# MoE dispatch rewritten from three-way bf16 splits to direct fp32 matmuls, with its scratch layout, constants and semaphores reworked

A Trainium2 kernel in raw Bass, reviewed for correctness before it was run.

## The reference

~~~python
import jax, jax.numpy as jnp
from jax import lax
import numpy as np
D_MODEL = 1024
BATCH = 1
SEQ = 256
DEPTH = 2
MEM_LEN = 256
HEAD_DIM = 64
POOL_WINDOWS = (2, 4, 8, 16)
POOL_WIDTH = D_MODEL // 4
POOL_GROUP = POOL_WIDTH // len(POOL_WINDOWS)
DSA_HEADS = 8
DSA_WIDTH = DSA_HEADS * HEAD_DIM
DSA_PATTERNS = ((128, 1), (512, 4), (2048, 16))
DSA_BLOCK = 128
MEM_HEADS = 4
MEM_WIDTH = MEM_HEADS * HEAD_DIM
MIX_WIDTH = POOL_WIDTH + DSA_WIDTH + MEM_WIDTH
IN_WIDTH = POOL_WIDTH + 3 * DSA_WIDTH + MEM_WIDTH
SPLITS = (POOL_WIDTH, POOL_WIDTH + DSA_WIDTH, POOL_WIDTH + 2 * DSA_WIDTH, POOL_WIDTH + 3 * DSA_WIDTH)
ROPE_THETA = 500000.0
ROT_DIM = HEAD_DIM // 4
N_EXPERTS = 64
TOP_K = 8
N_GROUPS = 8
TOPK_GROUPS = 4
D_EXPERT = 256
D_SHARED = 256
ROUTED_SCALE = 2.5
MOE_BLOCK = 128
LN_EPS = 1e-5
DEEPNORM_ALPHA = (2 * DEPTH) ** 0.25
DEEPNORM_BETA = (8 * DEPTH) ** -0.25
kernel_name = "hybrid_pool_dilated_mem_moe_deepnorm"
F32 = jnp.float32
def layer_norm(x, g, b):
    xf = x.astype(F32)
    mu = xf.mean(-1, keepdims=True)
    var = jnp.square(xf - mu).mean(-1, keepdims=True)
    return ((xf - mu) * lax.rsqrt(var + LN_EPS) * g.astype(F32) + b.astype(F32)).astype(x.dtype)
def rope_tables(S):
    pos = jnp.arange(S, dtype=F32)
    inv = ROPE_THETA ** (-jnp.arange(0, ROT_DIM, 2, dtype=F32) / ROT_DIM)
    ang = pos[:, None] * inv[None, :]
    return jnp.cos(ang), jnp.sin(ang)
def partial_rotary(x, cos, sin):
    half = ROT_DIM // 2
    xr = x[..., :ROT_DIM].astype(F32)
    x1, x2 = xr[..., :half], xr[..., half:]
    c, s = cos[None, :, None, :], sin[None, :, None, :]
    rot = jnp.concatenate([x1 * c - x2 * s, x2 * c + x1 * s], axis=-1).astype(x.dtype)
    return jnp.concatenate([rot, x[..., ROT_DIM:]], axis=-1)
def multiscale_pool(u, w_pool, pool_scale):
    B, S, _ = u.shape
    grp = u.astype(F32).reshape(B, S, len(POOL_WINDOWS), POOL_GROUP)
    csum = jnp.cumsum(grp, axis=1)
    t = jnp.arange(S)
    outs = []
    for g, w in enumerate(POOL_WINDOWS):
        cg = csum[:, :, g]
        lag = jnp.pad(cg, ((0, 0), (w, 0), (0, 0)))[:, :S]
        cnt = jnp.minimum(t + 1, w).astype(F32)[None, :, None]
        outs.append((cg - lag) / cnt - grp[:, :, g])
    pooled = jnp.stack(outs, axis=2).astype(u.dtype)
    mixed = jnp.einsum('bsgc,gcd->bsgd', pooled, w_pool)
    return mixed.reshape(B, S, POOL_WIDTH) * pool_scale
def dilated_window_branch(q, k, v, dilation, lookback):
    B, S, H, Dh = q.shape
    L = S // dilation
    nb = -(-L // DSA_BLOCK)
    Lp = nb * DSA_BLOCK
    def split(a):
        a = a.reshape(B, L, dilation, H, Dh)
        return jnp.pad(a, ((0, 0), (0, Lp - L), (0, 0), (0, 0), (0, 0)))
    def band(a):
        a = jnp.pad(split(a), ((0, 0), (DSA_BLOCK, 0), (0, 0), (0, 0), (0, 0)))
        a = a.reshape(B, nb + 1, DSA_BLOCK, dilation, H, Dh)
        return jnp.concatenate([a[:, :-1], a[:, 1:]], axis=2)
    qs = split(q).reshape(B, nb, DSA_BLOCK, dilation, H, Dh).astype(F32)
    kb, vb = band(k).astype(F32), band(v).astype(F32)
    s = jnp.einsum('bnqrhd,bnkrhd->bnrhqk', qs, kb) * (Dh ** -0.5)
    qi = jnp.arange(DSA_BLOCK)[:, None]
    kj = jnp.arange(2 * DSA_BLOCK)[None, :]
    diff = qi + DSA_BLOCK - kj
    key_row = (jnp.arange(nb)[:, None, None] - 1) * DSA_BLOCK + kj[None]
    valid = ((diff >= 0) & (diff <= lookback))[None] & (key_row >= 0)
    s = jnp.where(valid[None, :, None, None], s, -jnp.inf)
    m = s.max(-1, keepdims=True)
    p = jnp.exp(s - m)
    den = p.sum(-1, keepdims=True)
    o = jnp.einsum('bnrhqk,bnkrhd->bnqrhd', p / den, vb)
    lse = (m + jnp.log(den))[..., 0]
    o = o.reshape(B, Lp, dilation, H, Dh)[:, :L].reshape(B, S, H, Dh)
    lse = lse.transpose(0, 1, 4, 2, 3).reshape(B, Lp, dilation, H)[:, :L].reshape(B, S, H)
    return o, lse
def dilated_attention(q, k, v):
    outs, lses = [], []
    for window, dilation in DSA_PATTERNS:
        o, lse = dilated_window_branch(q, k, v, dilation, window // dilation)
        outs.append(o)
        lses.append(lse)
    wts = jax.nn.softmax(jnp.stack(lses, axis=0), axis=0)
    return jnp.einsum('pbsh,pbshd->bshd', wts, jnp.stack(outs, axis=0))
def memory_attention(q, k, v):
    s = jnp.einsum('bshd,bmhd->bhsm', q.astype(F32), k.astype(F32)) * (HEAD_DIM ** -0.5)
    p = jax.nn.softmax(s, axis=-1)
    return jnp.einsum('bhsm,bmhd->bshd', p, v.astype(F32))
def hybrid_mixer(x, mem, w_in, w_pool, pool_scale, w_mem_kv, w_out, cos, sin):
    B, S, _ = x.shape
    h = x @ w_in
    u, q, k, v, qm = jnp.split(h, list(SPLITS), axis=-1)
    heads = lambda a: a.reshape(a.shape[0], a.shape[1], -1, HEAD_DIM)
    q = partial_rotary(heads(q), cos, sin)
    k = partial_rotary(heads(k), cos, sin)
    y_pool = multiscale_pool(u, w_pool, pool_scale)
    y_dsa = dilated_attention(q, k, heads(v)).astype(x.dtype).reshape(B, S, DSA_WIDTH)
    km, vm = jnp.split(mem @ w_mem_kv, 2, axis=-1)
    y_mem = memory_attention(heads(qm), heads(km), heads(vm)).astype(x.dtype).reshape(B, S, MEM_WIDTH)
    return jnp.concatenate([y_pool, y_dsa, y_mem], axis=-1) @ w_out
def swiglu(x, wg, wu, wd):
    return (jax.nn.silu(x @ wg) * (x @ wu)) @ wd
def route(xf, w_router, router_bias):
    N = xf.shape[0]
    scores = jax.nn.sigmoid((xf @ w_router).astype(F32))
    biased = scores + router_bias.astype(F32)
    grp_score = lax.top_k(biased.reshape(N, N_GROUPS, -1), 2)[0].sum(-1)
    _, grp_idx = lax.top_k(grp_score, TOPK_GROUPS)
    grp_mask = jax.nn.one_hot(grp_idx, N_GROUPS, dtype=F32).sum(-2) > 0
    expert_mask = jnp.repeat(grp_mask, N_EXPERTS // N_GROUPS, axis=-1)
    _, top_idx = lax.top_k(jnp.where(expert_mask, biased, -jnp.inf), TOP_K)
    top_w = jnp.take_along_axis(scores, top_idx, axis=-1)
    top_w = top_w / top_w.sum(-1, keepdims=True) * ROUTED_SCALE
    return top_idx, top_w
def routed_experts(xf, top_idx, top_w, w_gate, w_up, w_down):
    N, D = xf.shape
    A = N * TOP_K
    e_flat = top_idx.reshape(A)
    tok_flat = jnp.repeat(jnp.arange(N, dtype=jnp.int32), TOP_K)
    order = jnp.argsort(e_flat)
    e_sorted, tok_sorted = e_flat[order], tok_flat[order]
    w_sorted = top_w.reshape(A)[order]
    counts = jnp.bincount(e_flat, length=N_EXPERTS)
    padded = (counts + MOE_BLOCK - 1) // MOE_BLOCK * MOE_BLOCK
    pend = jnp.cumsum(padded)
    pstart = pend - padded
    start = jnp.cumsum(counts) - counts
    dest = pstart[e_sorted] + jnp.arange(A) - start[e_sorted]
    n_blocks = -(-A // MOE_BLOCK) + N_EXPERTS
    rows_tok = jnp.zeros((n_blocks * MOE_BLOCK,), jnp.int32).at[dest].set(tok_sorted)
    block_e = jnp.minimum(jnp.searchsorted(pend, jnp.arange(n_blocks) * MOE_BLOCK, side='right'), N_EXPERTS - 1)
    xb = xf[rows_tok].reshape(n_blocks, MOE_BLOCK, D)
    def expert_block(args):
        xblk, e = args
        return swiglu(xblk, w_gate[e], w_up[e], w_down[e])
    yb = lax.map(expert_block, (xb, block_e)).reshape(n_blocks * MOE_BLOCK, D)
    contrib = yb[dest] * w_sorted[:, None].astype(yb.dtype)
    return jax.ops.segment_sum(contrib, tok_sorted, num_segments=N)
def moe_ffn(x, w_router, router_bias, w_gate, w_up, w_down, ws_gate, ws_up, ws_down):
    B, S, D = x.shape
    xf = x.reshape(B * S, D)
    top_idx, top_w = route(xf, w_router, router_bias)
    y = routed_experts(xf, top_idx, top_w, w_gate, w_up, w_down) + swiglu(xf, ws_gate, ws_up, ws_down)
    return y.reshape(B, S, D)
def setup_inputs(seed: int = 0) -> dict:
    key = jax.random.key(seed)
    ks = jax.random.split(key, 20)
    nrm = lambda k, shape, scale: jax.random.normal(k, shape, F32) * scale
    L, D, E = DEPTH, D_MODEL, N_EXPERTS
    return {
        "x": nrm(ks[0], (BATCH, SEQ, D), 1.0),
        "mem": nrm(ks[1], (BATCH, MEM_LEN, D), 1.0),
        "w_in": nrm(ks[2], (L, D, IN_WIDTH), D ** -0.5),
        "w_pool": nrm(ks[3], (L, len(POOL_WINDOWS), POOL_GROUP, POOL_GROUP), POOL_GROUP ** -0.5),
        "pool_scale": 1.0 + nrm(ks[4], (L, POOL_WIDTH), 0.1),
        "w_mem_kv": nrm(ks[5], (L, D, 2 * MEM_WIDTH), D ** -0.5),
        "w_out": nrm(ks[6], (L, MIX_WIDTH, D), MIX_WIDTH ** -0.5 * DEEPNORM_BETA),
        "ln1_g": 1.0 + nrm(ks[7], (L, D), 0.02),
        "ln1_b": nrm(ks[8], (L, D), 0.02),
        "w_router": nrm(ks[9], (L, D, E), D ** -0.5),
        "router_bias": nrm(ks[10], (L, E), 0.01),
        "w_gate": nrm(ks[11], (L, E, D, D_EXPERT), D ** -0.5),
        "w_up": nrm(ks[12], (L, E, D, D_EXPERT), D ** -0.5),
        "w_down": nrm(ks[13], (L, E, D_EXPERT, D), D_EXPERT ** -0.5 * DEEPNORM_BETA),
        "ws_gate": nrm(ks[14], (L, D, D_SHARED), D ** -0.5),
        "ws_up": nrm(ks[15], (L, D, D_SHARED), D ** -0.5),
        "ws_down": nrm(ks[16], (L, D_SHARED, D), D_SHARED ** -0.5 * DEEPNORM_BETA),
        "ln2_g": 1.0 + nrm(ks[17], (L, D), 0.02),
        "ln2_b": nrm(ks[18], (L, D), 0.02),
    }
def reference(x, mem, w_in, w_pool, pool_scale, w_mem_kv, w_out, ln1_g, ln1_b, w_router, router_bias,
              w_gate, w_up, w_down, ws_gate, ws_up, ws_down, ln2_g, ln2_b):
    cos, sin = rope_tables(x.shape[1])
    for l in range(DEPTH):
        mix = hybrid_mixer(x, mem, w_in[l], w_pool[l], pool_scale[l], w_mem_kv[l], w_out[l], cos, sin)
        x = layer_norm(DEEPNORM_ALPHA * x + mix, ln1_g[l], ln1_b[l])
        ffn = moe_ffn(x, w_router[l], router_bias[l], w_gate[l], w_up[l], w_down[l],
                      ws_gate[l], ws_up[l], ws_down[l])
        x = layer_norm(DEEPNORM_ALPHA * x + ffn, ln2_g[l], ln2_b[l])
    return x
_drawn_inputs = setup_inputs
def setup_inputs(seed=0):
    import zlib
    import numpy as np
    out = dict(_drawn_inputs(seed))
    spreads = {}
    factors = {}
    for name, (base, spread) in spreads.items():
        noise = np.random.default_rng([zlib.crc32(name.encode()), seed]).standard_normal(out[name].shape)
        drawn = base * np.exp(spread * noise) if base else spread * noise
        out[name] = __import__('jax').numpy.asarray(drawn.astype(out[name].dtype))
    for name, factor in factors.items():
        out[name] = (out[name] * factor).astype(out[name].dtype)
    return out
~~~

## The kernel before

This version passed the check below.

Parts that the change does not touch are left out, as marked.

~~~python
from contextlib import ExitStack
import numpy as np
import concourse.bass as bass
from concourse import mybir
F32 = mybir.dt.float32
BF16 = mybir.dt.bfloat16
I32 = mybir.dt.int32
ALU = mybir.AluOpType
ACT = mybir.ActivationFunctionType
AX = mybir.AxisListType
P = 128
DEPTH, D, S = 2, 1024, 256
NT = S // P
KD = D // P
HD = 64
DSA_HEADS, MEM_HEADS = 8, 4
SCALE = HD ** -0.5
WINDOWS = (2, 4, 8, 16)
PATTERNS = ((128, 1), (512, 4), (2048, 16))
ROT = HD // 4
POOL_W = D // 4
E, TOPK, GROUPS, TOP_GROUPS = 64, 8, 8, 4
F = 256
KF = F // P
SLOTS = 32
PAIRS = E // 2
SMALL_W = KD * E + E + 2 * HD + 2
SCRATCH = 9920
BLOCKS = PAIRS // 2
USES = [len(range(g, PAIRS, 3)) for g in range(3)]
ROUNDS = P // SLOTS
ROUTED_SCALE = 2.5
ALPHA = float((2 * DEPTH) ** 0.25)
EPS = 1e-5
BIG = 1e30
GONE = -3e38
CONSTS = {}
_at = 0
for _n, _w in (("ident", P), ("slot", SLOTS), ("tri", GROUPS * GROUPS),
               ("cos", S), ("sin", S), ("bias", 3 * P)):
    CONSTS[_n] = (_at, _at + _w)
    _at += _w
NCONST = _at
def constants():
# ... lines 45 to 47 left out
    i, j = np.arange(P)[:, None], np.arange(P)[None]
    put("ident", i == j)
    put("slot", np.arange(SLOTS)[None])
    g = np.arange(GROUPS)
# ... lines 52 to 77 left out
ROTATE = list(range(32))
ROTATE[0:ROT] = [d + ROT // 2 for d in range(ROT // 2)] + list(range(ROT // 2))
HEAD_PAIRS = (DSA_HEADS + MEM_HEADS) // 2
DSA_PAIRS = DSA_HEADS // 2
# ... lines 82 to 94 left out
BANK_OF, ORDER = {}, {}
# ... lines 96 to 101 left out
CHUNKS = ["kv", "q", "k", "v", "uqm", "wo0", "wo1", "sgu", "sd"]
LAST_USE = ["vm", "raw1", "raw3", "v1", "qm", "wo2", "wo3", "sh1", "acc3"]
W_CHUNK = KD * 512
def build(nc, x, xt, memt, dense, shared_dn, small_w, ln1_g, ln1_b, w_gu, w_dn, ln2_g, ln2_b,
          consts, before_ones, pool_mat, out):
    with ExitStack() as ctx:
        def sb(name, shape, dt=F32):
            return ctx.enter_context(nc.sbuf_tensor(name, shape, dt))
        def sem(name):
            return ctx.enter_context(nc.semaphore(name))
        bank = [ctx.enter_context(nc.psum_tensor(f"bank{i}", [P, 512], F32)) for i in range(8)]
        acc = bank[0:4]
        G, H, Y = bank[4], bank[5], bank[6:8]
        slots = sb("slots", [P, 3, 3 * W_CHUNK])
        xs = sb("xs", [P, NT, D])
        xT = sb("xT", [P, KD, S])
        cst = sb("cst", [P, NCONST])
        r8 = sb("r8", [P, 2048])
        small = sb("small", [P, 76])
        identb = sb("identb", [P, P], BF16)
        bo = sb("bo", [P, P])
        sw = sb("sw", [P, SMALL_W])
        power = sb("power", [P, 1])
        scratch = sb("scratch", [P, SCRATCH])
        off = [0]
        def part(n, dt=F32):
            v = scratch[:, off[0]:off[0] + n]
            off[0] += n
            assert off[0] <= SCRATCH, off[0]
            return v if dt == F32 else v.bitcast(dt)
        qkT = part(8 * S).rearrange("p (c s) -> p c s", s=S)
        vv = part(NT * 512).rearrange("p (t n) -> p t n", t=NT)
# ... lines 134 to 139 left out
        raw = part(2 * 512).rearrange("p (b n) -> p b n", b=2)
        off[0] -= 2 * 512
        probs = [part(2 * 3 * P).rearrange("p (h n) -> p h n", h=2) for _ in range(2)]
        probs += [qkT[:, 4 * c:4 * c + 4, :].rearrange("p (h c) s -> p h (c s)", h=2) for c in range(2)]
        pT = part(2 * 512).rearrange("p (h n) -> p h n", h=2)
        rt = pT[:, 0, :]
        memT = [mixT, xT[:]]
        def prob_of(c):
            return probs[c % 2] if c < DSA_PAIRS else probs[2 + c - DSA_PAIRS]
        off[0] = 0
        xsp = part(NT * 3 * D // 2, BF16).rearrange("p (t s d) -> p t s d", t=NT, s=3)
        xres = part(NT * D).rearrange("p (t d) -> p t d", t=NT)
        yres = xres[:, 0, :]
        off[0] -= D
        xg_odd = part(KD * 2 * P)
        ysp = part(3 * D // 2, BF16).rearrange("p (s d) -> p s d", s=3)
        hh = part(2 * F).rearrange("p (t n) -> p t n", t=NT)
        hT = part(2 * F)
        sg = part(2 * F).rearrange("p (t n) -> p t n", t=NT)
        sel = part(2 * NT * P // 2, BF16).rearrange("p (b t c) -> p b t c", b=2, t=NT)
        selT = part(2 * P // 2, BF16).rearrange("p (b s) -> p b s", b=2)
        pos = part(NT * E)
        w3 = part(NT * E * 3 // 2, BF16).rearrange("p (t e s) -> p t e s", t=NT, s=3)
        off[0] = NT * 3 * D // 2 + D + KD * 2 * P
        sig = part(NT * E)
        biased = part(NT * E)
        masked = part(NT * E)
        chosen = part(NT * E)
        wts = part(NT * E)
        wres = part(NT * E)
        chosenb = part(NT * E // 2, BF16)
        g8 = part(NT * GROUPS * 8)
        gs = part(NT * GROUPS)
        cmp1 = part(GROUPS * GROUPS)
        cmp2 = part(GROUPS * GROUPS)
        rank = part(NT * GROUPS)
        gneg = part(NT * GROUPS)
        top = part(NT * 8)
        assert off[0] <= NT * 3 * D // 2 + D + KD * 2 * P + 3 * D // 2
        counts_i = sb("counts_i", [P, 1], I32)
        xg = [v.rearrange("p (k r e s) -> p k r e s", k=KD, r=2, e=2)
              for v in (xT[:].rearrange("p k s -> p (k s)"), xg_odd)]
        GU = [slots[:, i, 0:2 * W_CHUNK].rearrange("p (e j k n) -> p e j k n", e=2, j=2, k=KD) for i in range(3)]
        DN = [slots[:, i, 2 * W_CHUNK:].rearrange("p (e k n) -> p e k n", e=2, k=KF) for i in range(3)]
        region = [slots[:, 2, i * W_CHUNK:(i + 1) * W_CHUNK] for i in range(3)]
        W = [r.rearrange("p (k n) -> p k n", k=KD) for r in region]
        wr = sw[:, 0:KD * E].rearrange("p (k e) -> p k e", k=KD)
        rb = sw[:, KD * E:KD * E + E]
# ... lines 188 to 191 left out
        def cc(name):
            return cst[:, CONSTS[name][0]:CONSTS[name][1]]
        ident = cc("ident")
        pool_sb = r8[:].rearrange("p (t g s) -> p t g s", t=NT, g=len(WINDOWS))
        lng, lnb = r8[:, 0:D], r8[:, D:2 * D]
# ... lines 197 to 203 left out
        wsum = small[:, 62:64]
        wrec = small[:, 64:66]
        wslot = small[:, 66:68]
        cntf = small[:, 68:69]
        unread = small[:, 69:70]
        varp = small[:, 70:72]
        full = [sem(f"bank{i}_full") for i in range(8)]
        read = [sem(f"bank{i}_read") for i in range(8)]
        const_in = sem("const_in")
        carried = sem("carried")
        x_in = sem("x_in")
        setup_done = sem("setup_done")
        small_in = sem("small_in")
        pool_in = sem("pool_in")
        ln_in = sem("ln_in")
        chunk_in = [[sem(f"chunk_in{i}_{h}") for h in range(2)] for i in range(3)]
        memt_in = [sem(f"memt_in{h}") for h in range(2)]
        xt_in = sem("xt_in")
        x_ready = sem("x_ready")
        qk_sb = sem("qk_sb")
        negm_rd = sem("negm_rd")
        exp_rd = sem("exp_rd")
        p_rd = sem("p_rd")
        var_rd = sem("var_rd")
        varp_rd = sem("varp_rd")
        rstd_rd = sem("rstd_rd")
        power_set = sem("power_set")
        chosen_rd = sem("chosen_rd")
        route_rd = sem("route_rd")
        w3_rd = sem("w3_rd")
        split_hi = sem("split_hi")
        split_rs = sem("split_rs")
        split_rd = sem("split_rd")
        ssilu = sem("ssilu")
        dve_link = sem("dve_link")
        out_done = sem("out_done")
        class Pass:
            def __init__(self, tag):
                self.sel_rd = sem(f"{tag}_sel_rd")
                self.g_full = sem(f"{tag}_g_full")
                self.g_sb = sem(f"{tag}_g_sb")
                self.selT_ps = sem(f"{tag}_selT_ps")
# ... lines 246 to 262 left out
        def stand_alone(eng):
            eng.sem_inc(carried, 1)
        def x_at(l, i, t):
            return x_ready, 4 * l + 2 * i + t + 2
        def x_before(l):
# ... lines 268 to 307 left out
        def _(sp):
# ... lines 309 to 342 left out
            for l in range(DEPTH):
# ... lines 344 to 356 left out
                if l == 0:
                    sp.dma_start(cst[:], consts).then_inc(const_in, 16)
                    sp.dma_start(bo[:], before_ones).then_inc(const_in, 16)
                else:
                    sp.wait_ge(main.y_full, 2 * last + 2)
# ... lines 362 to 366 left out
                if l == 0:
                    sp.dma_start(xs[:], x[0].rearrange("(t p) d -> p t d", p=P)).then_inc(x_in, 16)
                else:
                    sp.wait_ge(*x_before(l))
# ... lines 371 to 381 left out
                chunk(l, 8)
                sp.wait_ge(*x_at(l, 0, NT - 1))
                norms(l, ln2_g, ln2_b)
                sp.wait_ge(*full_at(l, "sh1"))
# ... lines 386 to 394 left out
            for t in range(NT):
                sp.wait_ge(*x_at(DEPTH - 1, 1, t))
                sp.dma_start(out[0, t * P:(t + 1) * P, :], xs[:, t, :]).then_inc(out_done, 16)
            sp.wait_ge(out_done, 16 * NT)
        @block.tensor
        def _(pe):
# ... lines 401 to 403 left out
            def filled(l, name, ins):
                ins.then_inc(full[BANK_OF[name]], 1)
            def chunk_wait(l, c, halves=(0, 1)):
                for h in halves:
                    pe.wait_ge(chunk_in[c % 3][h], 48 * l + 16 * (c // 3) + 16)
            def gather(ps, B, quarter, buf, to=G):
                for kk in range(2):
                    k = 2 * quarter + kk
                    for t in range(NT):
                        for s in range(3):
                            m = pe.matmul(to[:].rearrange("p (k x t c) -> p k x t c", k=2, x=4, t=NT)[:, kk, :, t, :],
                                          xsp[:, t, s, k::KD], sel[:, buf, t, :].rearrange("p (x c) -> p x c", x=4),
                                          start=s == 0, stop=s == 2)
                m.then_inc(ps.g_full, 1)
            def turn_sel(ps, q):
                if ps is not main:
                    stand_alone(pe)
                gb = G[:].bitcast(BF16)
                half = sel[:, q // 2 % 2, :, 64 * (q % 2):64 * (q % 2) + 64]
                for t in range(NT):
                    pe.transpose(gb[64 * t:64 * t + 64, 0:P], half[:, t, :], identb[:])
                for t in range(NT):
                    wq = w3[:, t].rearrange("p (r e) s -> p r (e s)", e=2)
                    m = pe.matmul(G[64 * t:64 * t + 64, 256:262], half[:, t, :], wq[:, q, :],
                                  start=True, stop=True)
                m.then_inc(ps.selT_ps, 1)
            def combine(ps, n, b):
                pe.wait_ge(ps.lo_rd, 2 * n + 2)
                for half in range(2):
                    for s in range(3):
                        for t in range(NT):
                            m = pe.matmul(acc[2 * t + half][:, :], selT[64 * t:64 * t + 64, b, :],
                                          ysp[64 * t:64 * t + 64, s, half * 512:(half + 1) * 512],
                                          start=False, stop=False, skip_group_check=True)
                m.then_inc(ps.comb, 1)
            def shared_turn(l):
                o = fill(l, "shT")
                for t in range(NT):
                    pe.wait_ge(*read_at(l, f"sh{t}"))
                    for kc in range(KF):
                        m = pe.transpose(o[:, (2 * t + kc) * P:(2 * t + kc + 1) * P], hh[:, t, kc::KF], ident)
                filled(l, "shT", m)
            def shared_down(l):
# ... lines 447 to 449 left out
                for t in range(NT):
                    for half in range(2):
                        name = f"acc{2 * t + half}"
                        o = fill(l, name)
                        for kc in range(KF):
                            m = pe.matmul(o[:, :], hT[:, (2 * t + kc) * P:(2 * t + kc + 1) * P],
                                          wd[:, kc, half * 512:(half + 1) * 512],
                                          start=kc == 0, stop=kc == KF - 1, skip_group_check=True)
                        filled(l, name, m)
            def run(ps, l, turn, round_):
                base = turn * PAIRS
                first_block = turn * BLOCKS
                first_fill = turn * 4 * BLOCKS
                pe.wait_ge(ps.sel_rd, first_block + 1)
                for f in range(4):
                    gather(ps, first_block, f, 0, bank[4 + f])
                pe.wait_ge(ps.g_sb, first_fill + 1)
                if round_ is None:
                    pe.wait_ge(w3_rd, l + 1)
                turn_sel(ps, 0)
                def body(n, q, g, b, use, first, last):
                    B, j = q // 2, q % 2
                    filling = B + 1 < BLOCKS
                    fills = first_fill + 4 * B + 4 + 2 * j
                    if j == 0:
                        pe.wait_ge(ps.g_sb, first_fill + 4 * B + 4)
                    pe.wait_ge(ps.w_in[0][g], (turn * USES[g] + use) * 16 + 16)
                    if not first:
# ... lines 478 to 520 left out
            for l in range(DEPTH):
# ... lines 522 to 607 left out
                def project(i, ks):
# ... lines 609 to 614 left out
                    for k in ks:
                        pe.wait_ge(*read_at(l, "pmix" if k < 2 else f"o{k - 2}"))
                        first = not any(j == i for j, _ in begun)
                        begun.add((i, k))
# ... lines 619 to 649 left out
                def outputs(c):
# ... lines 651 to 653 left out
                    if c < DSA_PAIRS:
                        for t, a, z, at in ((0, 0, S, 0), (1, P, S, S)):
                            for h in range(2):
                                u = 2 * c + h
                                m = pe.matmul(o[64 * h:64 * h + 64, a:z], vv[:, t, 64 * u:64 * u + 64], pT[:, h, at:at + z - a],
                                              start=t == 0, stop=t == 1)
                    else:
                        for t in range(2):
                            for h in range(2):
                                u = 2 * (c - DSA_PAIRS) + h
                                m = pe.matmul(o[64 * h:64 * h + 64, 0:S], vm[:, t, 64 * u:64 * u + 64], pT[:, h, t * S:(t + 1) * S],
                                              start=t == 0, stop=t == 1)
                    filled(l, f"o{c}", m)
                pe.wait_ge(qk_sb, 4 * l + 3)
                scores(0)
                values(0)
                scores(1)
                values(1)
                if l == 0:
                    pe.wait_ge(setup_done, 1)
                turn_probs(0)
                pe.wait_ge(qk_sb, 4 * l + 4)
                scores(2)
                pool_inputs(0)
                for name in ("v0", "v1"):
                    pe.wait_ge(*read_at(l, name))
                outputs(0)
                turn_probs(1)
                scores(3)
# ... lines 683 to 712 left out
                def turn_tile(t):
                    pe.wait_ge(*x_at(l, 0, t))
                    for j in range(2):
                        name = f"xTb{2 * t + j}"
# ... lines 717 to 748 left out
                pe.wait_ge(chosen_rd, 2 * l + 2)
                ch = [chosenb[:, t * E:(t + 1) * E] for t in range(NT)]
                for t in range(NT):
                    pe.matmul(o[:, t * E:(t + 1) * E], beforeb, ch[t], start=True, stop=True)
                for t in range(NT):
                    m = pe.matmul(o[:, (NT + t) * E:(NT + t + 1) * E], onesb, ch[t], start=True, stop=True)
                filled(l, "cum", m)
                shared_turn(l)
                shared_down(l)
                pe.wait_ge(split_rd, 2 * l + 2)
                run(main, l, l, None)
                branch(pe, l, within)
        @block.scalar
        def _(act):
            def copy(out_, in_, **kw):
                return act.activation(out_, in_, ACT.Copy, **kw)
            def take(l, name):
                act.wait_ge(*full_at(l, name))
                return bank[BANK_OF[name]]
            def evac(l, name, dst):
                copy(dst, take(l, name)[:, :]).then_inc(read[BANK_OF[name]], 1)
            def run(ps, l, turn, round_):
                base = turn * PAIRS
                first_fill = turn * 4 * BLOCKS
                def g_quarter(B, quarter, src=G):
                    act.wait_ge(ps.g_full, first_fill + 4 * B + quarter + 1)
                    dst = xg[B % 2][:, 2 * quarter:2 * quarter + 2].rearrange("p k r e s -> p (k r e s)")
                    copy(dst, src[:, :]).then_inc(ps.g_sb, 1)
                for f in range(4):
                    g_quarter(0, f, bank[4 + f])
                def body(n, q, g, b, use, first, last):
                    act.wait_ge(ps.h_full, n + 1)
                    act.activation(sg[:, 0, :], H[:, 0:F], ACT.Silu).then_inc(ps.silu_rd, 1)
                    if q // 2 + 1 < BLOCKS:
                        for f in range(2):
                            g_quarter(q // 2 + 1, 2 * (q % 2) + f)
                    act.wait_ge(ps.selT_sb, n + 1)
                    for half in range(2):
                        act.wait_ge(ps.y_full, 2 * n + half + 1)
                        copy(ysp[:, 0, half * 512:(half + 1) * 512], Y[half][:, :], scale=wslot[:, b:b + 1])\
                            .then_inc(ps.hi_rd, 1)
                    for half in range(2):
                        act.wait_ge(ps.res_rd, 2 * n + half + 1)
                        copy(ysp[:, 1, half * 512:(half + 1) * 512], yres[:, half * 512:(half + 1) * 512])\
                            .then_inc(ps.mid_rd, 1)
# ... lines 794 to 798 left out
            for l in range(DEPTH):
                begin(act, l, within)
                if l == 0:
                    act.wait_ge(power_set, 1)
                prepare(ACT.Exp)
                evac(l, "kmT", kmT.rearrange("p k s -> p (k s)"))
# ... lines 805 to 810 left out
                for i in range(4):
                    if i >= 2:
                        act.wait_ge(qk_sb, 4 * l + i - 1)
                    evac(l, f"raw{i}", raw[:, i % 2, :])
                def exps(c):
                    i = c % 2
                    for h in range(2):
                        u = 2 * c + h
                        act.wait_ge(negm_rd, 2 * HEAD_PAIRS * l + u + 1)
                        for t in range(NT):
                            if c < DSA_PAIRS:
# ... lines 822 to 826 left out
                            m = act.activation(prob_of(c)[:, h, a:z], src, ACT.Exp, bias=negm[i][:, 2 * h + t:2 * h + t + 1],
                                               scale=SCALE, accum_out=den[i][:, 2 * h + t:2 * h + t + 1])
                        m.then_inc(*((exp_rd, 1) if c < DSA_PAIRS else (read[BANK_OF[f"s{u}"]], 1)))
                def turned(c):
                    w = 3 * P if c < DSA_PAIRS else 4 * P
                    if c:
                        act.wait_ge(*full_at(l, f"o{c - 1}"))
                    for h in range(2):
                        name = f"pT{2 * c + h}"
                        s_ = take(l, name)
                        copy(pT[:, h, 0:w], s_[:, 0:w]).then_inc(read[BANK_OF[name]], 1)
                def heads_out(c):
                    name = f"o{c}"
                    copy(mixT[:, 2 + c, :], take(l, name)[:, 0:S]).then_inc(read[BANK_OF[name]], 1)
                exps(0)
                evac(l, "v0", vv[:, 0, :])
# ... lines 843 to 853 left out
                heads_out(2)
                turned(3)
                heads_out(3)
                exps(4)
                turned(4)
                exps(5)
                heads_out(4)
                turned(5)
                heads_out(5)
                def split(t, part):
                    if part == 0:
                        act.wait_ge(*x_at(l, 0, t))
                        copy(xsp[:, t, 0, :], xs[:, t, :]).then_inc(split_hi, 1)
                    else:
                        act.wait_ge(split_rs, 2 * l + t + 1)
                        copy(xsp[:, t, 1, :], xres[:, t, :]).then_inc(split_hi, 1)
                def turned_tile(t):
                    for j in range(2):
                        name = f"xTb{2 * t + j}"
                        copy(xT[:, 4 * j:4 * j + 4, t * P:(t + 1) * P],
                             take(l, name)[:, :].rearrange("p (k s) -> p k s", k=4)).then_inc(read[BANK_OF[name]], 1)
                def exp_logits(t):
                    name = f"logit{t}"
                    act.activation(sig[:, t * E:(t + 1) * E], take(l, name)[:, 0:E], ACT.Exp, scale=-1.0)\
                        .then_inc(read[BANK_OF[name]], 1)
                def shared_silu(t):
                    act.wait_ge(*full_at(l, f"sh{t}"))
                    act.activation(sg[:, t, :], bank[BANK_OF[f"sh{t}"]][:, 0:F], ACT.Silu).then_inc(ssilu, 1)
                turned_tile(0)
                split(0, 0)
                exp_logits(0)
                turned_tile(1)
                split(1, 0)
                exp_logits(1)
                prepare(ACT.Silu)
                split(0, 1)
                shared_silu(0)
                shared_silu(1)
                evac(l, "shT", hT)
                split(1, 1)
                run(main, l, l, None)
                branch(act, l, within)
        @block.vector
        def _(dve):
            dve.memset(small[:], 0.0)
            dve.memset(power[:], -0.5).then_inc(power_set, 1)
            for s_ in [*read, x_ready]:
                dve.sem_inc(s_, 1)
            dve.wait_ge(const_in, 32)
            dve.tensor_copy(identb[:], ident).then_inc(setup_done, 1)
            links = [0]
            def link(ins):
                links[0] += 1
                ins.then_inc(dve_link, 1)
                dve.wait_ge(dve_link, links[0])
            def take(l, name):
                dve.wait_ge(*full_at(l, name))
                return bank[BANK_OF[name]]
            def evac(l, name, dst):
                dve.tensor_copy(dst, take(l, name)[:, :]).then_inc(read[BANK_OF[name]], 1)
            def residual_stats(l, i, t, names):
                for h in range(2):
                    v = xs[:, t, h * 512:(h + 1) * 512]
                    dve.scalar_tensor_tensor(v, v, ALPHA, take(l, names[h])[:, :], ALU.mult, ALU.add)\
                        .then_inc(read[BANK_OF[names[h]]], 1)
                for h in range(2):
                    dve.wait_ge(*read_at(l, names[h]))
                    m = dve.bn_stats(stats[:, t, h, :], xs[:, t, h * 512:(h + 1) * 512])
                link(m)
                dve.bn_aggr(mv[:, t, :], stats[:, t, :, :]).then_inc(var_rd, 1)
            def normalised(l, i, t):
                dve.wait_ge(rstd_rd, 4 * l + 2 * i + t + 1)
                dve.wait_ge(ln_in, 64 * l + 32 * i + 32)
                v = xs[:, t, :]
                link(dve.scalar_tensor_tensor(v, v, mv[:, t, 0:1], lng, ALU.subtract, ALU.mult))
                dve.scalar_tensor_tensor(v, v, rstd[:, t:t + 1], lnb, ALU.mult, ALU.add).then_inc(x_ready, 1)
            def split_residual(l, t):
                dve.wait_ge(split_hi, 4 * l + t + 1)
                dve.tensor_tensor(xres[:, t, :], xs[:, t, :], xsp[:, t, 0, :], ALU.subtract).then_inc(split_rs, 1)
            def split_last(l, t):
                dve.wait_ge(split_hi, 4 * l + 2 + t + 1)
                dve.tensor_tensor(xsp[:, t, 2, :], xres[:, t, :], xsp[:, t, 1, :], ALU.subtract).then_inc(split_rd, 1)
            def weights(l, t):
                def tile(v, n=E):
                    return v[:, t * n:(t + 1) * n]
                chosen_, sig_, wts_, wres_ = map(tile, (chosen, sig, wts, wres))
                link(dve.tensor_tensor_reduce(wts_, chosen_, sig_, 1.0, 0.0, ALU.mult, ALU.add, wsum[:, t:t + 1]))
                link(dve.reciprocal(wrec[:, t:t + 1], wsum[:, t:t + 1]))
                link(dve.tensor_scalar(wts_, wts_, wrec[:, t:t + 1], ROUTED_SCALE, ALU.mult, ALU.mult))
                part3 = [w3[:, t, :, s_] for s_ in range(3)]
                link(dve.tensor_copy(part3[0], wts_))
                link(dve.tensor_tensor(wres_, wts_, part3[0], ALU.subtract))
                link(dve.tensor_copy(part3[1], wres_))
                m = dve.tensor_tensor(part3[2], wres_, part3[1], ALU.subtract)
                if t == NT - 1:
                    m.then_inc(w3_rd, 1)
            def count_slots(l):
                dve.wait_ge(*read_at(l, "cum"))
                dve.tensor_copy(counts_i[:], cntf).then_inc(route_rd, 1)
            def run(ps, l, turn, round_):
                base = turn * PAIRS
                if round_ is not None:
                    dve.tensor_scalar(pos, pos, -float(SLOTS), None, ALU.add).then_inc(ps.pos_rd, 1)
                    dve.wait_ge(ps.pos_rd, round_ + 1)
                slots = cc("slot").unsqueeze(1).to_broadcast([P, 4, SLOTS])
                posv = pos.rearrange("p (t e) -> p t e", t=NT)
                def build_sel(B):
                    for t in range(NT):
                        m = dve.tensor_tensor(sel[:, B % 2, t, :].rearrange("p (e c) -> p e c", e=4), slots,
                                              posv[:, t, 4 * B:4 * B + 4].unsqueeze(2).to_broadcast([P, 4, SLOTS]), ALU.is_equal)
                    m.then_inc(ps.sel_rd, 1)
                def take_selT(n, b):
                    dve.wait_ge(ps.selT_ps, n + 1)
                    dve.tensor_copy(selT[:, b, :], G[:].bitcast(BF16)[:, 0:P])
                    for t in range(NT):
                        for e in range(2):
                            r0 = 64 * t + 32 * e
                            m = dve.tensor_reduce(wslot[r0:r0 + 32, b:b + 1], G[r0:r0 + 32, 256 + 3 * e:259 + 3 * e],
                                                  AX.X, ALU.add)
                    m.then_inc(ps.selT_sb, 1)
                build_sel(0)
                if round_ is None:
                    split_residual(l, 1)
                    split_last(l, 0)
                    split_last(l, 1)
                    weights(l, 0)
                    weights(l, 1)
                    count_slots(l)
                take_selT(base, 0)
                def body(n, q, g, b, use, first, last):
                    if q % 2 == 0 and q // 2 + 1 < BLOCKS:
                        if not first:
                            dve.wait_ge(ps.selT_ps, n)
                        build_sel(q // 2 + 1)
                    dve.wait_ge(ps.silu_rd, n + 1)
                    dve.tensor_tensor(hh[:, 0, :], sg[:, 0, :], H[:, F:2 * F], ALU.mult).then_inc(ps.h_rd, 1)
                    dve.wait_ge(ps.hT_ps, n + 1)
                    dve.tensor_copy(hT[:, 0:F], H[:, 0:F]).then_inc(ps.hT_sb, 1)
# ... lines 992 to 994 left out
                    for half in range(2):
                        dve.wait_ge(ps.hi_rd, 2 * n + half + 1)
                        dve.scalar_tensor_tensor(yres[:, half * 512:(half + 1) * 512], Y[half][:, :], wslot[:, b:b + 1],
                                                 ysp[:, 0, half * 512:(half + 1) * 512], ALU.mult, ALU.subtract)\
                            .then_inc(ps.res_rd, 1)
                    if not last:
                        take_selT(n + 1, 1 - b)
                    for half in range(2):
                        dve.wait_ge(ps.mid_rd, 2 * n + half + 1)
                        dve.tensor_tensor(ysp[:, 2, half * 512:(half + 1) * 512], yres[:, half * 512:(half + 1) * 512],
                                          ysp[:, 1, half * 512:(half + 1) * 512], ALU.subtract).then_inc(ps.lo_rd, 1)
                pairs_of_pass(base, body, 0, (lambda: load_count(dve, l)) if round_ is None else None)
                if round_ is not None:
# ... lines 1008 to 1016 left out
            for l in range(DEPTH):
# ... lines 1018 to 1025 left out
                for i in range(4):
# ... lines 1027 to 1033 left out
                    link(dve.tensor_tensor(rt2, rt2, sin2, ALU.mult))
                    dve.tensor_tensor(dst, dst, rt2, ALU.add).then_inc(qk_sb, 1)
                def pool_scaled():
                    dve.wait_ge(small_in, 16 * l + 16)
# ... lines 1038 to 1041 left out
                def maxima(c):
# ... lines 1043 to 1046 left out
                    for h in range(2):
# ... lines 1048 to 1056 left out
                        else:
                            link(dve.tensor_reduce(mx_, o[:, :].rearrange("p (t s) -> p t s", t=NT), AX.X, ALU.max))
                        dve.tensor_scalar(negm[i][:, 2 * h:2 * h + 2], mx_, -SCALE, None, ALU.mult).then_inc(negm_rd, 1)
                def normalise(c):
                    i = c % 2
                    cuts = ((0, 0, P), (1, P, 3 * P)) if c < DSA_PAIRS else ((0, 0, S), (1, S, 2 * S))
                    for h in range(2):
# ... lines 1064 to 1070 left out
                        for t, a, z in cuts:
                            m = dve.tensor_scalar(prob_of(c)[:, h, a:z], prob_of(c)[:, h, a:z], r_[:, t:t + 1], None, ALU.mult)
                        m.then_inc(p_rd, 1)
                maxima(0)
# ... lines 1075 to 1082 left out
                maxima(4)
                pool_scaled()
                normalise(4)
                maxima(5)
                normalise(5)
                if l == 0:
                    dve.wait_ge(x_in, 16)
                residual_stats(l, 0, 0, ("wo0", "wo1"))
                normalised(l, 0, 0)
                split_residual(l, 0)
                def choose(t):
                    def tile(v, n=E):
                        return v[:, t * n:(t + 1) * n]
                    sig_, biased_, masked_, chosen_ = map(tile, (sig, biased, masked, chosen))
                    g8_, gs_, rank_, gneg_ = tile(g8, GROUPS * 8), tile(gs, GROUPS), tile(rank, GROUPS), tile(gneg, GROUPS)
                    dve.wait_ge(*read_at(l, f"logit{t}"))
                    link(dve.tensor_scalar(sig_, sig_, 1.0, None, ALU.add))
                    link(dve.reciprocal(sig_, sig_))
                    link(dve.tensor_tensor(biased_, sig_, rb, ALU.add))
                    stand_alone(dve)
                    for j in range(GROUPS):
                        m = dve.max(g8_[:, 8 * j:8 * j + 8], biased_[:, 8 * j:8 * j + 8])
                    link(m)
                    g8v = g8_.rearrange("p (j k) -> p j k", k=8)
                    link(dve.tensor_tensor(gs_, g8v[:, :, 0], g8v[:, :, 1], ALU.add))
                    other = gs_.unsqueeze(1).to_broadcast([P, GROUPS, GROUPS])
                    own = gs_.unsqueeze(2).to_broadcast([P, GROUPS, GROUPS])
# ... lines 1110 to 1112 left out
                    link(dve.tensor_tensor(c2, other, own, ALU.is_equal))
                    link(dve.tensor_tensor(cmp2, cmp2, cc("tri"), ALU.mult))
                    link(dve.tensor_tensor(cmp1, cmp1, cmp2, ALU.add))
                    link(dve.tensor_reduce(rank_, c1, AX.X, ALU.add))
# ... lines 1117 to 1126 left out
                    link(dve.tensor_scalar(chosen_, chosen_, GONE / 2, None, ALU.is_lt))
                    dve.tensor_copy(tile(chosenb), chosen_).then_inc(chosen_rd, 1)
                def expert_outputs(t):
                    dve.wait_ge(ssilu, 2 * l + t + 1)
# ... lines 1131 to 1140 left out
                link(dve.scalar_tensor_tensor(pos, o[:, 0:NT * E], 1.0, chosen, ALU.add, ALU.mult))
                dve.tensor_reduce(cntf, o[:, NT * E:2 * NT * E], AX.X, ALU.max).then_inc(read[BANK_OF["cum"]], 1)
                link(dve.tensor_scalar(pos, pos, -1.0, None, ALU.add))
                run(main, l, l, None)
# ... lines 1145 to 1147 left out
        def _(pool):
            for l in range(DEPTH):
                for i in range(2):
                    for t in range(NT):
                        n = 4 * l + 2 * i + t + 1
                        pool.wait_ge(var_rd, n)
                        pool.tensor_scalar(varp[:, t:t + 1], mv[:, t, 1:2], EPS, None, ALU.add).then_inc(varp_rd, 1)
                        pool.wait_ge(varp_rd, n)
                        pool.tensor_tensor(rstd[:, t:t + 1], varp[:, t:t + 1], power[:, 0:1], ALU.pow).then_inc(rstd_rd, 1)
def kernel(**inputs):
# ... lines 1158 to 1185 left out
    for name, v in given.items():
        v = np.ascontiguousarray(v)
        arrays[f"in_{name}"] = v
        args.append(nc.dram_tensor(f"in_{name}", v.shape, mybir.dt.from_np(v.dtype), kind="ExternalInput").ap())
    args.append(nc.dram_tensor("out_x", (1, S, D), F32, kind="ExternalOutput").ap())
# ... lines 1191 to 1194 left out
~~~

## The change

The expert gather used to multiply three bf16 pieces of the activations by a bf16 selection matrix. This version feeds the fp32 activations `xs` and an fp32 `sel` straight to the PE. The selection transpose becomes an fp32 matmul against `ident`, and the slot weights come from one fp32 matmul with `wts`. That removes the split work on ScalarE and VectorE, along with `xsp`, `xres`, `w3`, `identb` and their semaphores, and it shrinks the scratch area.

~~~diff
--- before.py
+++ after.py
@@ -24,9 +24,9 @@
 KF = F // P
 SLOTS = 32
 PAIRS = E // 2
 SMALL_W = KD * E + E + 2 * HD + 2
-SCRATCH = 9920
+SCRATCH = 9728
 BLOCKS = PAIRS // 2
 USES = [len(range(g, PAIRS, 3)) for g in range(3)]
 ROUNDS = P // SLOTS
 ROUTED_SCALE = 2.5
@@ -117,9 +117,8 @@
         xT = sb("xT", [P, KD, S])
         cst = sb("cst", [P, NCONST])
         r8 = sb("r8", [P, 2048])
         small = sb("small", [P, 76])
-        identb = sb("identb", [P, P], BF16)
         bo = sb("bo", [P, P])
         sw = sb("sw", [P, SMALL_W])
         power = sb("power", [P, 1])
         scratch = sb("scratch", [P, SCRATCH])
@@ -146,37 +145,33 @@
         memT = [mixT, xT[:]]
         def prob_of(c):
             return probs[c % 2] if c < DSA_PAIRS else probs[2 + c - DSA_PAIRS]
         off[0] = 0
-        xsp = part(NT * 3 * D // 2, BF16).rearrange("p (t s d) -> p t s d", t=NT, s=3)
-        xres = part(NT * D).rearrange("p (t d) -> p t d", t=NT)
-        yres = xres[:, 0, :]
-        off[0] -= D
+        yres = part(D)
+        sel = part(2 * NT * P).rearrange("p (b t c) -> p b t c", b=2, t=NT)
+        off[0] += 4 * D - D - 2 * NT * P
         xg_odd = part(KD * 2 * P)
         ysp = part(3 * D // 2, BF16).rearrange("p (s d) -> p s d", s=3)
         hh = part(2 * F).rearrange("p (t n) -> p t n", t=NT)
         hT = part(2 * F)
         sg = part(2 * F).rearrange("p (t n) -> p t n", t=NT)
-        sel = part(2 * NT * P // 2, BF16).rearrange("p (b t c) -> p b t c", b=2, t=NT)
         selT = part(2 * P // 2, BF16).rearrange("p (b s) -> p b s", b=2)
         pos = part(NT * E)
-        w3 = part(NT * E * 3 // 2, BF16).rearrange("p (t e s) -> p t e s", t=NT, s=3)
-        off[0] = NT * 3 * D // 2 + D + KD * 2 * P
+        wts = part(NT * E)
+        off[0] = 4 * D + KD * 2 * P
         sig = part(NT * E)
         biased = part(NT * E)
         masked = part(NT * E)
         chosen = part(NT * E)
-        wts = part(NT * E)
-        wres = part(NT * E)
         chosenb = part(NT * E // 2, BF16)
         g8 = part(NT * GROUPS * 8)
         gs = part(NT * GROUPS)
         cmp1 = part(GROUPS * GROUPS)
         cmp2 = part(GROUPS * GROUPS)
         rank = part(NT * GROUPS)
         gneg = part(NT * GROUPS)
         top = part(NT * 8)
-        assert off[0] <= NT * 3 * D // 2 + D + KD * 2 * P + 3 * D // 2
+        assert off[0] <= 4 * D + KD * 2 * P + 3 * D // 2
         counts_i = sb("counts_i", [P, 1], I32)
         xg = [v.rearrange("p (k r e s) -> p k r e s", k=KD, r=2, e=2)
               for v in (xT[:].rearrange("p k s -> p (k s)"), xg_odd)]
         GU = [slots[:, i, 0:2 * W_CHUNK].rearrange("p (e j k n) -> p e j k n", e=2, j=2, k=KD) for i in range(3)]
@@ -211,9 +206,8 @@
         read = [sem(f"bank{i}_read") for i in range(8)]
         const_in = sem("const_in")
         carried = sem("carried")
         x_in = sem("x_in")
-        setup_done = sem("setup_done")
         small_in = sem("small_in")
         pool_in = sem("pool_in")
         ln_in = sem("ln_in")
         chunk_in = [[sem(f"chunk_in{i}_{h}") for h in range(2)] for i in range(3)]
@@ -229,12 +223,9 @@
         rstd_rd = sem("rstd_rd")
         power_set = sem("power_set")
         chosen_rd = sem("chosen_rd")
         route_rd = sem("route_rd")
-        w3_rd = sem("w3_rd")
-        split_hi = sem("split_hi")
-        split_rs = sem("split_rs")
-        split_rd = sem("split_rd")
+        weights_rd = sem("weights_rd")
         ssilu = sem("ssilu")
         dve_link = sem("dve_link")
         out_done = sem("out_done")
         class Pass:
@@ -409,23 +400,19 @@
             def gather(ps, B, quarter, buf, to=G):
                 for kk in range(2):
                     k = 2 * quarter + kk
                     for t in range(NT):
-                        for s in range(3):
-                            m = pe.matmul(to[:].rearrange("p (k x t c) -> p k x t c", k=2, x=4, t=NT)[:, kk, :, t, :],
-                                          xsp[:, t, s, k::KD], sel[:, buf, t, :].rearrange("p (x c) -> p x c", x=4),
-                                          start=s == 0, stop=s == 2)
+                        m = pe.matmul(to[:].rearrange("p (k x t c) -> p k x t c", k=2, x=4, t=NT)[:, kk, :, t, :],
+                                      xs[:, t, k::KD], sel[:, buf, t, :].rearrange("p (x c) -> p x c", x=4),
+                                      start=True, stop=True)
                 m.then_inc(ps.g_full, 1)
             def turn_sel(ps, q):
                 if ps is not main:
                     stand_alone(pe)
-                gb = G[:].bitcast(BF16)
                 half = sel[:, q // 2 % 2, :, 64 * (q % 2):64 * (q % 2) + 64]
                 for t in range(NT):
-                    pe.transpose(gb[64 * t:64 * t + 64, 0:P], half[:, t, :], identb[:])
-                for t in range(NT):
-                    wq = w3[:, t].rearrange("p (r e) s -> p r (e s)", e=2)
-                    m = pe.matmul(G[64 * t:64 * t + 64, 256:262], half[:, t, :], wq[:, q, :],
+                    pe.matmul(G[64 * t:64 * t + 64, 0:P], half[:, t, :], ident, start=True, stop=True)
+                    m = pe.matmul(G[64 * t:64 * t + 64, 256:258], half[:, t, :], wts[:, t * E + 2 * q:t * E + 2 * q + 2],
                                   start=True, stop=True)
                 m.then_inc(ps.selT_ps, 1)
             def combine(ps, n, b):
                 pe.wait_ge(ps.lo_rd, 2 * n + 2)
@@ -464,9 +451,9 @@
                 for f in range(4):
                     gather(ps, first_block, f, 0, bank[4 + f])
                 pe.wait_ge(ps.g_sb, first_fill + 1)
                 if round_ is None:
-                    pe.wait_ge(w3_rd, l + 1)
+                    pe.wait_ge(weights_rd, l + 1)
                 turn_sel(ps, 0)
                 def body(n, q, g, b, use, first, last):
                     B, j = q // 2, q % 2
                     filling = B + 1 < BLOCKS
@@ -669,9 +656,9 @@
                 values(0)
                 scores(1)
                 values(1)
                 if l == 0:
-                    pe.wait_ge(setup_done, 1)
+                    pe.wait_ge(const_in, 32)
                 turn_probs(0)
                 pe.wait_ge(qk_sb, 4 * l + 4)
                 scores(2)
                 pool_inputs(0)
@@ -754,9 +741,8 @@
                     m = pe.matmul(o[:, (NT + t) * E:(NT + t + 1) * E], onesb, ch[t], start=True, stop=True)
                 filled(l, "cum", m)
                 shared_turn(l)
                 shared_down(l)
-                pe.wait_ge(split_rd, 2 * l + 2)
                 run(main, l, l, None)
                 branch(pe, l, within)
         @block.scalar
         def _(act):
@@ -859,15 +845,8 @@
                 exps(5)
                 heads_out(4)
                 turned(5)
                 heads_out(5)
-                def split(t, part):
-                    if part == 0:
-                        act.wait_ge(*x_at(l, 0, t))
-                        copy(xsp[:, t, 0, :], xs[:, t, :]).then_inc(split_hi, 1)
-                    else:
-                        act.wait_ge(split_rs, 2 * l + t + 1)
-                        copy(xsp[:, t, 1, :], xres[:, t, :]).then_inc(split_hi, 1)
                 def turned_tile(t):
                     for j in range(2):
                         name = f"xTb{2 * t + j}"
                         copy(xT[:, 4 * j:4 * j + 4, t * P:(t + 1) * P],
@@ -879,29 +858,23 @@
                 def shared_silu(t):
                     act.wait_ge(*full_at(l, f"sh{t}"))
                     act.activation(sg[:, t, :], bank[BANK_OF[f"sh{t}"]][:, 0:F], ACT.Silu).then_inc(ssilu, 1)
                 turned_tile(0)
-                split(0, 0)
                 exp_logits(0)
                 turned_tile(1)
-                split(1, 0)
                 exp_logits(1)
                 prepare(ACT.Silu)
-                split(0, 1)
                 shared_silu(0)
                 shared_silu(1)
                 evac(l, "shT", hT)
-                split(1, 1)
                 run(main, l, l, None)
                 branch(act, l, within)
         @block.vector
         def _(dve):
             dve.memset(small[:], 0.0)
             dve.memset(power[:], -0.5).then_inc(power_set, 1)
             for s_ in [*read, x_ready]:
                 dve.sem_inc(s_, 1)
-            dve.wait_ge(const_in, 32)
-            dve.tensor_copy(identb[:], ident).then_inc(setup_done, 1)
             links = [0]
             def link(ins):
                 links[0] += 1
                 ins.then_inc(dve_link, 1)
@@ -926,28 +899,17 @@
                 dve.wait_ge(ln_in, 64 * l + 32 * i + 32)
                 v = xs[:, t, :]
                 link(dve.scalar_tensor_tensor(v, v, mv[:, t, 0:1], lng, ALU.subtract, ALU.mult))
                 dve.scalar_tensor_tensor(v, v, rstd[:, t:t + 1], lnb, ALU.mult, ALU.add).then_inc(x_ready, 1)
-            def split_residual(l, t):
-                dve.wait_ge(split_hi, 4 * l + t + 1)
-                dve.tensor_tensor(xres[:, t, :], xs[:, t, :], xsp[:, t, 0, :], ALU.subtract).then_inc(split_rs, 1)
-            def split_last(l, t):
-                dve.wait_ge(split_hi, 4 * l + 2 + t + 1)
-                dve.tensor_tensor(xsp[:, t, 2, :], xres[:, t, :], xsp[:, t, 1, :], ALU.subtract).then_inc(split_rd, 1)
             def weights(l, t):
                 def tile(v, n=E):
                     return v[:, t * n:(t + 1) * n]
-                chosen_, sig_, wts_, wres_ = map(tile, (chosen, sig, wts, wres))
+                chosen_, sig_, wts_ = map(tile, (chosen, sig, wts))
                 link(dve.tensor_tensor_reduce(wts_, chosen_, sig_, 1.0, 0.0, ALU.mult, ALU.add, wsum[:, t:t + 1]))
                 link(dve.reciprocal(wrec[:, t:t + 1], wsum[:, t:t + 1]))
-                link(dve.tensor_scalar(wts_, wts_, wrec[:, t:t + 1], ROUTED_SCALE, ALU.mult, ALU.mult))
-                part3 = [w3[:, t, :, s_] for s_ in range(3)]
-                link(dve.tensor_copy(part3[0], wts_))
-                link(dve.tensor_tensor(wres_, wts_, part3[0], ALU.subtract))
-                link(dve.tensor_copy(part3[1], wres_))
-                m = dve.tensor_tensor(part3[2], wres_, part3[1], ALU.subtract)
+                m = dve.tensor_scalar(wts_, wts_, wrec[:, t:t + 1], ROUTED_SCALE, ALU.mult, ALU.mult)
                 if t == NT - 1:
-                    m.then_inc(w3_rd, 1)
+                    m.then_inc(weights_rd, 1)
             def count_slots(l):
                 dve.wait_ge(*read_at(l, "cum"))
                 dve.tensor_copy(counts_i[:], cntf).then_inc(route_rd, 1)
             def run(ps, l, turn, round_):
@@ -963,20 +925,16 @@
                                               posv[:, t, 4 * B:4 * B + 4].unsqueeze(2).to_broadcast([P, 4, SLOTS]), ALU.is_equal)
                     m.then_inc(ps.sel_rd, 1)
                 def take_selT(n, b):
                     dve.wait_ge(ps.selT_ps, n + 1)
-                    dve.tensor_copy(selT[:, b, :], G[:].bitcast(BF16)[:, 0:P])
+                    dve.tensor_copy(selT[:, b, :], G[:, 0:P])
                     for t in range(NT):
                         for e in range(2):
                             r0 = 64 * t + 32 * e
-                            m = dve.tensor_reduce(wslot[r0:r0 + 32, b:b + 1], G[r0:r0 + 32, 256 + 3 * e:259 + 3 * e],
-                                                  AX.X, ALU.add)
+                            m = dve.tensor_copy(wslot[r0:r0 + 32, b:b + 1], G[r0:r0 + 32, 256 + e:257 + e])
                     m.then_inc(ps.selT_sb, 1)
                 build_sel(0)
                 if round_ is None:
-                    split_residual(l, 1)
-                    split_last(l, 0)
-                    split_last(l, 1)
                     weights(l, 0)
                     weights(l, 1)
                     count_slots(l)
                 take_selT(base, 0)
@@ -1088,9 +1046,8 @@
                 if l == 0:
                     dve.wait_ge(x_in, 16)
                 residual_stats(l, 0, 0, ("wo0", "wo1"))
                 normalised(l, 0, 0)
-                split_residual(l, 0)
                 def choose(t):
                     def tile(v, n=E):
                         return v[:, t * n:(t + 1) * n]
                     sig_, biased_, masked_, chosen_ = map(tile, (sig, biased, masked, chosen))
~~~

## The check

The check is the build for the chip, then a run in the instruction-level simulator with its race detector on. The run must end, and the outputs must be finite and agree with the reference within bounds. The ways it can end:

A. it passes
B. a data race: two accesses to the same memory (SBUF, PSUM or DRAM) that nothing orders, a PSUM bank conflict among them
C. a semaphore race: a wait that different increments can meet, or an increment or clear that is not ordered with a wait and can change what the wait sees
D. deadlock or hang: instructions wait on each other for ever, whether the build finds the cycle, the simulator stops, or the run times out
E. NaN or inf turns up in an output or on the way
F. wrong values: finite, but they differ from the reference by more than the check allows
G. a read of memory that was never written or still holds another tile's data, or an access out of bounds
H. the build refuses the kernel: no space, an operand or instruction that the hardware rules do not allow, or a check of the builder such as low-precision accumulation
I. the chip stops the program with an error

## The review, before the run

**Scratch layout.** `yres` is words 0–1024 and `sel` is 1024–1536. The skip of 2560 puts `xg_odd` at 4096–6144 and `ysp` at 6144–7680, both as before. `hh`, `hT` and `sg` end at 9216, `selT` at 9344, `pos` at 9472 and `wts` at 9600. The routing temporaries start at 6144 and end at 7040, inside the asserted bound. The hidden attention parts are consistent with a total of 9728, and `part` asserts it.

**New overlaps.** `sel` and `yres` now lie on `qkT`, which also holds the memory heads' probabilities. DVE writes them only after `residual_stats` has waited for the `wo` banks, which PE fills after its last attention read. `wts` lies on `pT`, and the same chain orders it. In the next layer, `qkT` writes follow later PE fills. ACT's `yres` reads are ordered by `mid_rd`. Safe.

**Gather source.** PE has already executed `pe.wait_ge(*x_at(l, 0, t))` in `turn_tile`, so `xs` is complete. Nothing visible rewrites `xs` before the second residual, which needs the combined accumulators. Safe.

**Removed `split_rd` wait.** Banks 4–7 are refilled at the start of `run`. `sel_rd` still follows DVE's read of `cum`. `shared_turn` waits for the `sh` reads, and `shared_down` should wait for the `shT` evacuation because it needs `hT`. No other reader of those banks appears to remain.

**Weights.** `weights_rd` rises once per layer, on tile 1's last DVE instruction, and PE waits for `l + 1`. Tile 0's final write is earlier in the same queue, the same pattern as `w3_rd`. `sig` and `chosen` share space with `ysp`, whose first write still waits for `selT_sb`.

**Shapes and numerics.** `half[:, t, :]` as stationary and `ident` as moving give 64 slots by 128 tokens in `G[64t:64t+64, 0:P]`. The weight matmul writes columns 256 and 257, and rows `64t + 32e` take column `256 + e`. Each group is a single start/stop matmul, so cleared written-bits lose no sum (the Trainium skill, "PSUM — Partial Sum Buffer"). Casting 0/1 values to bf16 `selT` is exact. `sel` double buffering keeps its `selT_ps` guard.

**Constants: the least trusted place.** The change deletes `dve.wait_ge(const_in, 32)` together with the `identb` copy. PE's replacement is correct for PE: `pe.wait_ge(const_in, 32)` precedes `turn_probs(0)`. But that deleted wait covered every later DVE read of `cst`, not only the copy.

DVE uses `sin2` in `link(dve.tensor_tensor(rt2, rt2, sin2, ALU.mult))`, and later `cc("tri")` and `cc("slot")`; the attention bias is also a constant. The DMA `sp.dma_start(cst[:], consts)` signals completion only through `const_in`.

No other engine supplies the order in time. In layer 0, the rotary work produces `qk_sb` counts 1 to 4. PE waits for count 3, runs scores 0 and 1, and only then waits for `const_in`. The first rotary reads therefore cannot inherit PE's wait. ACT's visible waits before `raw0` cover only `power_set` and bank fills. No replacement wait appears on DVE.

Program order on SP does not help the first rotary reads, since issuing a DMA does not show that its data has landed (the Trainium skill, "DMA: Bandwidth & Descriptors"), and the DMAs that `raw0` needs are all issued before the `cst` copy. Even if the constants arrive early in simulated time, the read and the write are unordered and the race detector should report them. If they arrive late, the read meets unwritten bytes. A second `const_in` wait in the omitted lines before the rotary loop would close this. One there would have been redundant in the earlier version.

Chances: A 0.30, B 0.56, C 0.01, D 0.02, E 0.02, F 0.02, G 0.04, H 0.03, I 0.00.

Forecast: B

## The result

The version failed with a data race.

~~~text
RaceCondition: Single-core race (core 0)
READ(cst) without proper synchronization with prior op WRITE(cst) that updates const_in to 16, but this READ only waited on const_in >= 0. The prior op is SDMA packets on HWDGE queue of SP (qSPDynamicHW) engines 0,1,2,3,4,5,6,7,8,9,10,11,12,13,14,15 (#7 on engine 0).
Prior Instruction I-59 :  SP DMACopy out=[dt.float32@cst_set:[[1120, 128], [1, 1120]]] in=[dt.float32@in_consts_set:[[1120, 128], [1, 1120]]] queue=qSPDynamicHW mode=Copy oob_is_err=True cce_op=AluOpType.bypass single_packet=False ant_dge_precooked=True  update:S[const_in]+=16
Current Instruction I-17007 : DVE TensorTensor wait:S[bank2_read]>=2 out=[dt.float32@scratch_set:[[9728, 128], [1, 512]]] in=[dt.float32@scratch_set+7168:[[9728, 128], [1, 512]], dt.float32@cst_set+224:[[1120, 128], [0, 2], [1, 256]]] op=AluOpType.mult 
~~~

## The repair

A later version passed the same check. Against the failing version:

~~~diff
--- before.py
+++ after.py
@@ -973,18 +973,20 @@
             within = ExitStack()
             more_rounds(dve, run)
             for l in range(DEPTH):
                 begin(dve, l, within)
                 if l:
                     last_norm(l - 1)
                     t, j = 1, 1
                     dve.tensor_copy(xT[:, 4 * j:4 * j + 4, t * P:(t + 1) * P],
                                     take(l, "xTa3")[:, :].rearrange("p (k s) -> p k s", k=4)).then_inc(read[BANK_OF["xTa3"]], 1)
+                if l == 0:
+                    dve.wait_ge(const_in, 32)
                 cos2 = cc("cos").unsqueeze(1).to_broadcast([P, 2, S])
                 sin2 = cc("sin").unsqueeze(1).to_broadcast([P, 2, S])
                 for i in range(4):
                     dve.wait_ge(*read_at(l, f"raw{i}"))
                     dst = qkT[:, 2 * i:2 * i + 2, :]
                     rt2 = rt.rearrange("p (c s) -> p c s", s=S)
                     if i:
                         dve.wait_ge(qk_sb, 4 * l + i)
                     dve.tensor_tensor(dst, raw[:, i % 2, :].rearrange("p (c s) -> p c s", s=S), cos2, ALU.mult)
~~~

## Why

The change deletes two DVE lines together: `dve.wait_ge(const_in, 32)` and `dve.tensor_copy(identb[:], ident).then_inc(setup_done, 1)`. The copy had lost its purpose, because `identb` is gone. The wait had a second purpose that the code did not state. It stood before DVE's layer loop, so program order carried it to every later DVE read of `cst`.

The message fits that. The writer is the SP copy of all 1120 words per partition of `cst`, from `sp.dma_start(cst[:], consts).then_inc(const_in, 16)`. The reader is a DVE `TensorTensor` multiply whose second input starts at `cst_set+224`. In `CONSTS`, `ident` takes 128 words, `slot` 32 and `tri` 64, so `cos` starts at 224. The `[0, 2], [1, 256]` pattern is `cos2`, broadcast over two chunks.

The output is scratch words 0 to 511, which is `qkT[:, 2 * i:2 * i + 2, :]` at `i = 0`. The first input starts at word 7168, where `raw` lies. The instruction is therefore `dve.tensor_tensor(dst, raw[:, i % 2, :].rearrange("p (c s) -> p c s", s=S), cos2, ALU.mult)` on the first trip of the rotary loop.

Its only printed wait is `bank2_read>=2`, which covers the bank evacuation. Nothing had taught DVE anything about `const_in`, hence "only waited on const_in >= 0".

No other engine passes the ordering on in time. PE's new `pe.wait_ge(const_in, 32)` comes after `pe.wait_ge(qk_sb, 4 * l + 3)`, and DVE raises `qk_sb` at the end of each rotary trip. PE's wait is therefore later than the read in question. The visible ACT waits before the `raw0` evacuation are on `power_set` and bank fills. SP raises `const_in` through the DMA alone.

The repair puts `if l == 0: dve.wait_ge(const_in, 32)` just before the rotary loop. That is ahead of the reported read and, on one in-order queue, ahead of the later reads of `sin2`, `cc("tri")` and `cc("slot")`. Layer 0 is enough, because the constants are loaded only under `if l == 0`.

The count must be 32. The `cst` and `bo` copies each add 16 to the same semaphore, so 16 could be made up of partial completions of both. This supplies the missing ordering; it does not silence the detector.

Both added lines belong to the repair, and the rest of its hunk is context. The fp32 gather, the fp32 `turn_sel`, the new scratch layout, the removed splits and `weights_rd` are all kept in the version that passed. They are therefore not causes of this failure.

The run stopped at this first report. It does not show which other DVE reads of `cst` would have been reported, nor whether the constants had in fact landed when the multiply ran. Putting the wait back at its old place before the loop should also work; not run.

## On a chip

It could do harm on a chip: the multiply could read `cst` before the constants had landed, and the rotated q would then be wrong with no error raised. This rests on the code, which leaves the two unordered, and on the Trainium skill's page "DMA: Bandwidth & Descriptors", which says that only the full semaphore count shows the data has landed. How often the DMA would lose the race is not shown, and no chip run was made.

## The review in hindsight

The forecast of B was right, and the cause is the one the review named. The deciding step was to ask what else the deleted wait protected: "that deleted wait covered every later DVE read of `cst`, not only the copy." It then tested the replacement by position. PE waits for `qk_sb` count 3 before its own `const_in` wait, so the first rotary reads cannot inherit that wait.

The tool reported the `cos2` multiply, one of the lines left out of the listing. The review pointed at the printed `sin2` multiply in the same loop, which comes later and needs the same ordering. It also said what would close the suspicion, a `const_in` wait before the rotary loop, and the repair adds exactly that. The chance left on A rested on the omitted lines, which could have held such a wait. The passages that cleared the fp32 gather, the layout and the removed splits agree with the repaired run. The printed runs show no flaw in the review's argument.

## What to carry to other kernels

When a change deletes an instruction together with the wait in front of it, list every later read of the data the wait covered, on that engine and on any engine that got the order from it. In a hand-synchronised kernel one early wait can order a whole queue's reads. Moving the wait to another engine helps only if that engine passes the order on before the first read, so place both in code order. When several DMAs in flight share a semaphore, check that the wait counts all of them, since a smaller count does not tell which bytes have landed.
